# A change to a kernel

A Trainium2 kernel in raw Bass. Each change is traced through the code before it is run; then its result is given, and at the end why.

## The inputs

From the reference program:

~~~python
D_MODEL = 1024
BATCH = 1
SEQ = 256
DEPTH = 2
D_FF = 2816
CHUNK = 128
A_GROUPS = 8
A_GROUP_DIM = 128
A_WIDTH = A_GROUPS * A_GROUP_DIM
B_HEAD_DIM = 64
B_WIDTH = D_MODEL
B_HEADS = B_WIDTH // B_HEAD_DIM
DECAY_LORA = 64
AAA_LORA = 64
MV_LORA = 32
GATE_WIDTH = 2 * D_MODEL
SHIFT_WIDTH_FIRST = 3 * B_WIDTH + DECAY_LORA + AAA_LORA
SHIFT_WIDTH_REST = SHIFT_WIDTH_FIRST + MV_LORA
IN_WIDTH_FIRST = GATE_WIDTH + 2 * A_WIDTH + SHIFT_WIDTH_FIRST
IN_WIDTH_REST = GATE_WIDTH + 2 * A_WIDTH + SHIFT_WIDTH_REST
NORM_EPS = 1e-6
LN_EPS = 1e-5
GN_EPS = 64e-5
_first_inputs = first_inputs
_narrow_inputs = first_inputs
N_MIXERS = 2
HEAD_DIM = 64
FOX_HEADS = D_MODEL // HEAD_DIM
DIL_HEADS = D_MODEL // HEAD_DIM
DIL_CONFIGS = ((128, 1), (512, 4), (2048, 16))
N_DIL_GROUPS = len(DIL_CONFIGS)
ROPE_THETA = 500000.0
ROPE_DIM = HEAD_DIM // 4
Q_BLOCK = 128
EPS = 1e-6
MACARON_WEIGHT = 0.5
N_SUBLAYERS = 3
N_FOX_LAYERS = (DEPTH + 1) // 2
N_DIL_LAYERS = DEPTH // 2
def setup_inputs(seed=0):
    out = dict(first_inputs(seed))
    for name, value in second_inputs(seed + 1).items():
        if name != "x":
            out[name + "_2"] = value
    return out
def setup_inputs(seed=0):
    import zlib
    import numpy as np
    out = dict(_drawn_inputs(seed))
    spreads = {}
    factors = {'mod_b_2': 8.0,
     'norm_g_2': 8.0,
     'fox_b_f_2': 2.909,
     'fox_q_g_2': 8.0,
     'fox_k_g_2': 8.0,
     'dil_q_g_2': 8.0,
     'dil_k_g_2': 8.0}
    for name, (base, spread) in spreads.items():
        noise = np.random.default_rng([zlib.crc32(name.encode()), seed]).standard_normal(out[name].shape)
        drawn = base * np.exp(spread * noise) if base else spread * noise
        out[name] = __import__('jax').numpy.asarray(drawn.astype(out[name].dtype))
    for name, factor in factors.items():
        out[name] = (out[name] * factor).astype(out[name].dtype)
    return out
~~~

## The kernel

This version passes the check below. Parts that the changes do not touch are left out, as marked.

~~~python
import numpy as np
import concourse.bass as bass
from concourse import mybir
F32 = mybir.dt.float32
F32R = mybir.dt.float32r
I32 = mybir.dt.int32
I8 = mybir.dt.int8
ALU = mybir.AluOpType
ACT = mybir.ActivationFunctionType
AX = mybir.AxisListType
P = 128
T = 256
# ... lines 13 to 36 left out
COL = {}
_at = 0
for _l in range(2):
    for _name, _n in (("ffn1_norm", 8), ("mix_norm", 8), ("ffn2_norm", 8), ("ln_g", 8), ("ln_b", 8),
                      ("mu", 26), ("a0", 8), ("v0", 8), ("k_k", 8), ("k_a", 8), ("r_k", 8),
                      ("gn_g", 8), ("gn_b", 8)):
        COL[_name, _l] = _at
        _at += _n
for _name, _n in (("final_norm", 8), ("norm_g", 48), ("fox_g", 2), ("dil_g", 6)):
    COL[_name] = _at
    _at += _n
NCOLS = _at
# ... lines 49 to 77 left out
GROUP_STEPS = ({2: "mean", 4: "square", 6: "var", 7: "invert0", 8: "invert1", 9: "invert2", 10: "invert3"},
               {0: "root", 2: "scale", 4: "affine", 6: "bonus", 8: "high", 10: "rest"})
# ... lines 80 to 95 left out
def attention_steps(l):
# ... lines 97 to 99 left out
    def task(n, logits, exp, probs, values):
        after(logits, "logits", n)
        after(exp, "exp", n)
        after(exp, "scale", n)
# ... lines 104 to 109 left out
    if l == 0:
# ... lines 111 to 114 left out
        for s, (reduce, turn, first) in enumerate(((6, 8, 9), (12, 15, 16), (18, 20, 21), (22, 24, 25))):
# ... lines 116 to 138 left out
    order = ("values", "o", "probs", "turn", "logits", "copy", "gate", "gate_log", "gate_sum", "decay", "reduce", "exp",
             "scale", "root", "norm")
# ... lines 141 to 145 left out
        elif half in FILLS[l]:
# ... lines 147 to 162 left out
class Plan:
# ... lines 164 to 188 left out
    def load_units(self, count=1):
        for _ in range(count):
            n = sum(kind == "unit" for kind, _ in self.items)
# ... lines 192 to 197 left out
def make_plan():
# ... lines 199 to 209 left out
    for l in range(2):
        ffn(2 * l)
        p.stream(("mix", l), 37)
        for s in range(13):
            p.use(("shift", l, s), "dve")
# ... lines 215 to 240 left out
        for c, i, a, b in SOLVE:
# ... lines 242 to 270 left out
            if c == DT - 1:
                for n, steps in enumerate(PA_STEPS):
# ... lines 273 to 291 left out
    for l in range(2):
        ffn(4 + 2 * l)
        p.stream(("mix", 2 + l), (13, 36)[l])
# ... lines 295 to 322 left out
        elif i in (4, 6):
            p.load_units((13, 36)[(i - 4) // 2] + 4)
    p.load_units(p.units - sum(kind == "unit" for kind, _ in p.items))
# ... lines 326 to 332 left out
PLAN = make_plan()
def build_program(nc, src, out):
    sem = {}
    def signal(name):
        sem[name] = nc.alloc_semaphore(name)
        return sem[name]
# ... lines 339 to 355 left out
    cols = place("columns", [P, NCOLS])
# ... lines 357 to 364 left out
    state_scale = nc.alloc_sbuf_tensor_at("state_scale", [P, 3], F32, offset=pieces_at + 2112)
    arena = at[0] + (-at[0]) % 32
    KB = 1024
    def over(name, shape, kb, dt=F32):
        return place(name, shape, dt, where=arena + int(kb * KB))
    hidden = over("hidden_split", [P, FT, 2, T], 0, F32R)[:].rearrange("p c a t -> p a c t")
    silu = over("silu", [P, 3, T], 62)
    product = over("gated", [P, 3, T], 65)
    final_rstd = over("final_rstd", [P, T], 60.75)
    rough = over("rough_split", [P, 2, DT, T + 2], 44.25, F32R)
    units = over("unit_sums", [P, 3, 2, T], 68)
    unit_bias = over("unit_biases", [P, 3, 2], 60.5)
    r_ = over("r", [P, DT, T], 0)
    k_ = over("k", [P, DT, T], 8)
    v_ = over("v", [P, DT, T], 16)
    decay = over("decay", [P, NCH, D], 24)
    a_ = over("a", [P, DT, T], 32)
    kk = over("kk", [P, DT, T], 40)
    va = over("va_tokens", [P, NCH, D], 48)
    va_scratch = over("va_scratch", [P, NCH, D], 64)
    kkn = over("key_norms", [HEADS, T], 72)
    va_sum = over("va_sums", [P, NCH, 4], 104.25)
# ... lines 387 to 392 stand in the diff
    B = 78
    raw_shift = over("raw_shift", [P, 2, 2, T + 1], B)
    diff = over("diff", [P, 2, T], B + 4.0625)
    w2a2 = over("w2a2", [P, D], B + 6.0625)
    v2 = over("v2", [32, D], B + 10.0625)
    w0_b = over("w0_rows", [P, D], B + 14.0625)
    bs_b = over("bs_rows", [P, D], B + 18.0625)
    pair = over("pair", [P, 2, 2, T], 64)
    e_pos = nc.alloc_sbuf_tensor_at("exp_pos", [P, NCH, CH + 1], F32, offset=pieces_at)
    e_neg = nc.alloc_sbuf_tensor_at("exp_neg", [P, NCH, CH + 1], F32, offset=pieces_at + 1056)
    gbk = (over("scores_0", [P, 4, 4 * CH], 64), over("scores_1", [P, 4, 4 * CH], 72))
    tq = over("inverse_blocks", [P, 2, 2, 4, SUB], 80)
    q_full = over("inverse_t", [P, 2, 4, CH], 84)
    z_ = over("z", [P, 2, 4, SUB], 88)
    ar = over("alpha_rho", [P, 3, NCH, 2 * CH], 90)
    beta = over("beta", [P, NCH, CH], 100.125)
    kappa = over("kappa", [P, NCH, CH], 101.125)
    kbt = over("kappa_beta_tok", [P, 2, 2, P], 102.125)
    rh = nc.alloc_sbuf_tensor_at("rhs", [P, P], F32, offset=pieces_at + 2144)
    ut = nc.alloc_sbuf_tensor_at("u_tokens", [P, P], F32, offset=pieces_at + 2656)
    s0 = nc.alloc_sbuf_tensor_at("state", [P, P], F32, offset=pieces_at + 3168)
    ya_hi = over("ya_hi", [P, DT, T], 48, F32R)
# ... lines 415 to 457 left out
    def col(name, i=0, l=None):
        a = COL[name if l is None else (name, l)] + i
        return cols[:, a:a + 1]
# ... lines 461 to 470 left out
    small_loaded = signal("small_loaded")
    hi_ready = signal("hi_ready")
    lo_ready = signal("lo_ready")
    halves_used = signal("halves_used")
    lin_filled = signal("lin_filled")
    emptied = {"act": signal("emptied_by_act"), "dve": signal("emptied_by_dve")}
    x_normed = signal("x_normed")
    squared = signal("squared")
    piece_used = signal("piece_used")
    norm_summed = signal("norm_summed")
    dve_step = signal("dve_step")
    act_step = signal("act_step")
    var_ready = signal("var_ready")
    root_ready = signal("root_ready")
    h_temp_ready = signal("h_temp_ready")
    h_hi_ready = signal("h_hi_ready")
    h_ready = signal("h_ready")
    silu_ready = signal("silu_ready")
    rough_hi = signal("rough_hi")
    rough_ready = signal("rough_ready")
    unit_gated = signal("unit_gated")
# ... lines 492 to 497 stand in the diff
    hidden_ready = signal("hidden_ready")
    mod_summed = signal("mod_summed")
    c_ready = signal("c_ready")
    mixed = signal("mixed")
    tanh_ready = signal("tanh_ready")
    decay_ready = signal("decay_ready")
    v_done = signal("v_done")
    kk_scaled = signal("kk_scaled")
    rk_ready = signal("rk_ready")
    rk_used = signal("rk_used")
    kk_inverted = signal("kk_inverted")
    kk_rooted = signal("kk_rooted")
    va_mean = signal("va_mean")
    va_rooted = signal("va_rooted")
    va_scaled = signal("va_scaled")
    va_ready = signal("va_ready")
    ya_temp = signal("ya_temp")
    ya_hi_ready = signal("ya_hi_ready")
    ya_ready = signal("ya_ready")
    scaled = signal("scaled")
    group_squared = signal("group_squared")
# ... lines 519 to 583 left out
    for l in range(2):
        add_ffn(2 * l)
        add_units([("shift", l, s) for s in range(13)] + [("va", l, s) for s in range(4)]
# ... lines 587 to 599 left out
    ADDED = {n: 2 * i for i, n in enumerate((0, 1, 2, 3, 4, 5, 8, 9, 10, 11, 12))}
# ... lines 601 to 606 left out
    for b in range(2):
        for l in range(2):
            if b == 0:
                norm_pieces(3 * l)
                norm_pieces(3 * l + 1)
                for s in range(4):
                    SQUARED["kk", l, s] = len(SQUARED) + 1
                    PIECE["kk", l, s] = add_piece(("kksum", l) if s == 3 else None)
# ... lines 615 to 627 left out
    def wait_emptied(eng, key):
        _, engine, count = PLAN.uses[key]
        eng.wait_ge(emptied[engine], count)
# ... lines 631 to 635 left out
    MIX_AT = {m: 2 * PLAN.unit["mix", m] for m in range(4)}
# ... lines 637 to 656 left out
        return t.rearrange("p (i r) -> p i r", r=4) if n == 11 else t
    def gain_of(n, c):
        if n >= 7:
            return gain2[:, n - 7, c:c + 1]
        l, w = divmod(n, 3)
        return col(("ffn1_norm", "mix_norm", "ffn2_norm")[w], c, l)
    def shift_row(n):
        l, sub = divmod(n - 7, 3)
        at_ = 72 * l + 24 * sub
        return mod[:, at_:at_ + DT].unsqueeze(2).to_broadcast([P, DT, 2])
    def first_half_of(n):
        return MIX_AT[(1, 4, 8, 11).index(n)] if n in (1, 4, 8, 11) else FFN_AT[(0, 2, 3, 5, 7, 9, 10, 12).index(n)]
    def gated(eng, i, j):
        eng.wait_ge(unit_gated, FT * i + j + 1)
    FFN_OF = {ffn_norm(i): i for i in range(8)}
    def is_early(i, j):
        return j < EARLY_FFN and ffn_norm(i) in ROUGH
    LATE = [(i, j) for i in range(8) for j in range(FT) if not is_early(i, j)]
    def unit_banks(i, j):
        return (lin[:, 0:2, :] if i % 2 == 0 else sv[:, 0:2, :], sv[:, 2:4, :],
                sv[:, 0:2, :] if i % 2 == 0 else lin[:, 0:2, :])[j % 3]
    def down_banks(d):
# ... lines 679 to 684 stand in the diff
        if n == 0:
            eng.wait_ge(x_loaded[i], 16)
        else:
            wait_emptied(eng, (*X_FROM[n], i))
    with nc.Block() as block:
        @block.sync
        def _(sp):
            for i in range(4):
                sp.dma_start(x[:, 2 * i:2 * i + 2, :], src["x"][:, 2 * i:2 * i + 2, :]).then_inc(x_loaded[i], 16)
                if i == 0:
                    sp.dma_start(cols[:], src["cols"]).then_inc(cols_loaded, 16)
                    sp.dma_start(const[:, 0:FIRST_CONSTS], src["const"][:, 0:FIRST_CONSTS]).then_inc(mean_loaded, 16)
            issued = [0]
            def load(count):
                for n in range(issued[0], issued[0] + count):
                    if n >= RAW_SLOTS:
                        kind, m = PLAN.items[n - RAW_SLOTS]
                        if kind == "unit":
                            sp.wait_ge(lo_ready, 2 * m + 2)
                        else:
                            sp.wait_ge(mod_summed, 2 * m + 2)
# ... lines 706 to 725 left out
            for l in range(2):
                load_to(PLAN.unit["mix", l])
                small(l)
            load_to(PLAN.unit["mix", 2])
# ... lines 730 to 733 left out
            load_to(PLAN.unit["mix", 3])
# ... lines 735 to 745 left out
        def _(pool):
# ... lines 747 to 763 left out
        def _(act):
            steps = [0]
            next_half = [0]
            def link(ins):
                steps[0] += 1
                ins.then_inc(act_step, 1)
                act.wait_ge(act_step, steps[0])
            def keep_ahead(w, ahead=AHEAD):
                while next_half[0] <= min(w + ahead, HALVES - 1):
# ... lines 773 to 777 left out
                    nc.scalar.activation(split[:, n % SPLIT_SLOTS, 0, :],
                                         raw[:, item % RAW_SLOTS, (n % 2) * HALF * P:(n % 2 + 1) * HALF * P],
                                         ACT.Copy).then_inc(hi_ready, 1)
# ... lines 781 to 795 left out
            def norm(n):
# ... lines 797 to 811 left out
                if n == 3:
                    link(nc.scalar.activation(final_weight[:], cols[:, COL["final_norm"]:COL["final_norm"] + DT],
# ... lines 814 to 818 left out
            def norm_square(n, i):
# ... lines 820 to 825 left out
                for t in range(2):
                    c = 2 * i + t
                    ins = nc.scalar.activation(pieces[:, p % 2, t, :], x[:, c, :], ACT.Square,
                                               scale=final_weight[:, c:c + 1])
# ... lines 830 to 836 left out
            def rough_high(n, i):
                x_wait(act, n, i)
                if n >= 7 and i == 0:
                    act.wait_ge(gains_ready, n - 6)
                    nc.scalar.activation(rough[:, 0, :, T:T + 2], shift_row(n), ACT.Copy)
                for c in (2 * i, 2 * i + 1):
                    ins = nc.scalar.activation(rough[:, 0, c, 0:T], x[:, c, :], ACT.Copy, scale=gain_of(n, c))
                ins.then_inc(rough_hi, 1)
            def split_h(n):
                m = n if n < 6 else n - 1
                for s, tiles in enumerate(NORM_STEPS):
# ... lines 848 to 851 left out
                    if n < 6:
                        nc.scalar.activation(h[:, 0, c:c + len(tiles), :],
                                             pieces[:, c // 2 % 2, c % 2:c % 2 + len(tiles), :], ACT.Copy)\
# ... lines 855 to 860 left out
            def ffn(i):
                base = FFN_AT[i]
                norm(ffn_norm(i))
                for j in range(FT):
# ... lines 865 to 872 left out
                    if not early:
                        wait_filled(act, ("gu", i, j))
                        nc.scalar.activation(units[:, n % 3, :, :], unit_banks(i, j)[:, :, T:2 * T], ACT.Copy)\
# ... lines 876 to 878 left out
                    wait_emptied(act, ("gu", i, j))
                    bias = unit_bias[:, n % 3, 0:1] if early and ffn_norm(i) >= 7 else 0.0
                    nc.scalar.activation(silu[:, n % 3, :], units[:, n % 3, 0, :], ACT.Silu, bias=bias)\
                        .then_inc(silu_ready, 1)
                hidden_high(i, FT - 1)
                for d in range(4):
                    halves = down_halves(d)
                    keep_ahead(base + 2 * FT + halves[1])
                    early_square(("down", i), d)
                    keep_ahead(base + 2 * FT + halves[-1])
            def hidden_high(i, j):
                n = FT * i + j
                gated(act, i, j)
                nc.scalar.activation(hidden[:, 0, j, :], product[:, n % 3, :], ACT.Copy).then_inc(hidden_hi, 1)
            def rwkv(l):
                base = MIX_AT[l]
                norm(3 * l + 1)
                for s in range(13):
                    keep_ahead(base + 2 * s + 1)
                    n = 13 * l + s
                    if s >= EARLY_UNITS:
                        wait_filled(act, ("shift", l, s))
# ... lines 901 to 907 stand in the diff
                        key_square(l, s - 10)
                keep_ahead(base + 2 * 13 - 1)
                for s in range(4):
                    wait_emptied(act, ("z", l, s))
                    part = decay[:, s // 2, (s % 2) * 512:(s % 2 + 1) * 512]
                    nc.scalar.activation(part, part, ACT.Sigmoid).then_inc(decay_ready, 1)
                for s in range(4):
                    bank = wait_filled(act, ("a", l, s))
                    for i in range(2):
                        ins = nc.scalar.activation(a_[:, 2 * s + i, :], bank[:, i * T:(i + 1) * T], ACT.Sigmoid,
                                                   bias=col("a0", 2 * s + i, l))
                    ins.then_inc(emptied["act"], 1)
                if l:
                    for s in range(4):
                        bank = wait_filled(act, ("vr", l, s))
                        if s >= 2:
                            act.wait_ge(v_done, s - 1)
                        for i in range(2):
                            ins = nc.scalar.activation(pair[:, s % 2, i, :], bank[:, i * T:(i + 1) * T],
                                                       ACT.Sigmoid, bias=col("v0", 2 * s + i, l))
                        ins.then_inc(emptied["act"], 1)
                key_square(l, 2)
# ... lines 930 to 940 left out
                for s in range(4):
# ... lines 942 to 944 left out
                    if s == 3:
                        act.wait_ge(va_scaled, l + 1)
                        for j in range(NCH):
                            ins = nc.scalar.activation(va[:, j, :], va[:, j, :], ACT.Identity,
                                                       scale=va_stat[:, 2, j:j + 1], bias=va_stat[:, 3, j:j + 1])
# ... lines 950 to 953 left out
                    if s == 1:
# ... lines 955 to 959 left out
                        nc.scalar.activation(va_stat[:, 2, :], va_stat[:, 1, :], ACT.Sqrt, scale=1.0 / D,
# ... lines 961 to 963 left out
                for c, i, a, b in SOLVE:
# ... lines 965 to 973 left out
                    if c < 0 and i < 2:
                        wait_emptied(act, ("bonus", l, 3))
                        for s in (2 * i, 2 * i + 1):
                            bank = wait_filled(act, ("vt", l, s))
                            nc.scalar.activation(v_[:, 2 * s:2 * s + 2, :], pairs(bank), ACT.Copy)\
# ... lines 979 to 982 left out
                    if c < 0 and i == SGU_HIGH:
                        act.wait_ge(ya_temp, 4 * l + 4)
                        for n in range(4):
                            nc.scalar.activation(ya_hi[:, 2 * n:2 * n + 2, :], u_[:, 2 * n:2 * n + 2, :], ACT.Copy)\
# ... lines 987 to 1000 left out
                for s in range(4):
                    keep_ahead(proj + 8 + 2 * s + 1)
                    act.wait_ge(merged_ready, 4 * l + s + 1)
                    nc.scalar.activation(h[:, 0, 2 * s:2 * s + 2, :], merged[:, 2 * s:2 * s + 2, :], ACT.Copy)\
                        .then_inc(merged_hi, 1)
                    for m in VALUES_BACK[s] if l == 0 else ():
                        bank = wait_filled(act, ("vback", l, m))
                        nc.scalar.activation(v_first[:, 2 * m:2 * m + 2, :], pairs(bank), ACT.Copy)\
# ... lines 1009 to 1012 left out
            def key_square(l, s):
                act.wait_ge(kk_scaled, 4 * l + s + 1)
                square(("kk", l, s), kk[:, 2 * s:2 * s + 2, :])
            def group_norm(stage, l, s):
                w = slice(2 * s, 2 * s + 2)
                if stage == "square":
                    wait_emptied(act, ("gmean", l, s))
                    nc.scalar.activation(k_[:, w, :], r_[:, w, :], ACT.Square).then_inc(group_squared, 1)
                elif stage == "root":
                    root(k_[:, w, :], k_[:, w, :])
                elif stage == "high":
                    act.wait_ge(yb_temp, 4 * l + s + 1)
                    nc.scalar.activation(yb_hi[:, w, :], r_[:, w, :], ACT.Copy).then_inc(yb_hi_ready, 1)
            def solve(stage, l, c):
# ... lines 1027 to 1030 left out
                if stage == "cum":
# ... lines 1032 to 1036 left out
                    nc.scalar.activation(e_neg[:], cum, ACT.Exp, scale=-1.0).then_inc(emptied["act"], 1)
                elif stage == "score0":
                    bank = wait_filled(act, ("kbt", l, c))
                    nc.scalar.activation(kbt[:, b, :, :], bank[:, 0:2 * P].rearrange("p (a t) -> p a t", a=2),
                                         ACT.Copy).then_inc(emptied["act"], 1)
                elif stage == "zlast":
                    act.wait_ge(z_done[b], 6 * n + 6)
                    nc.scalar.activation(z_[0:SUB, b, :, :], zlast_bank[0:SUB], ACT.Copy).then_inc(z_ready[b], 1)
                    act.wait_ge(t_ready[b], 6 * n + 6)
                    nc.scalar.activation(q_full[SUB:CH, b, :, 0:SUB], tq[SUB:CH, b, 1, :, :], ACT.Copy)
                    for hh in range(2):
                        ins = nc.scalar.activation(q_full[0:SUB, b, 2 * hh:2 * hh + 2, SUB:CH],
                                                   tq[0:SUB, b, 1, 2 * (1 - hh):2 * (2 - hh), :], ACT.Copy)
                    ins.then_inc(q_copied[b], 1)
                elif stage[0] == "z":
                    act.wait_ge(z_done[b], 6 * n + int(stage[1]) + 1)
                    nc.scalar.activation(z_[:, b, :, :], z_bank, ACT.Copy).then_inc(z_ready[b], 1)
                elif stage == "y":
                    bank = wait_filled(act, ("y", l, c))
                    nc.scalar.activation(r_[:, c, :], bank[:, 0:T], ACT.Copy).then_inc(emptied["act"], 1)
            def attention(l):
# ... lines 1058 to 1064 left out
                for step, n in ATTENTION[l]:
# ... lines 1066 to 1075 left out
                    elif step == "root":
# ... lines 1077 to 1080 left out
                        nc.scalar.activation(qk_rs[:, m % 2, :], qk_ms[:, m % 2, :], ACT.Sqrt, scale=1.0 / HD,
                                             bias=c_("norm_eps")).then_inc(qk_rooted, 1)
                    elif step == "turn":
# ... lines 1084 to 1087 left out
                        for i in range(2):
                            gain = col("fox_g", i) if l == 0 else col("dil_g", 2 * g + i)
                            ins = nc.scalar.activation(qk[:, s % 2, g, i, :, :], sv[:, 2 + i, :], ACT.Copy, scale=gain)
                        ins.then_inc(turn_read, 1)
                    elif step == "exp":
# ... lines 1093 to 1096 left out
                        for hh in range(2):
                            lg = logits[:, n % 2, hh, 0:w]
                            ins = nc.scalar.activation(lg, lg, ACT.Exp, scale=HD ** -0.5, bias=st[:, 2 + hh:3 + hh],
                                                       accum_out=st[:, 4 + hh:5 + hh])
                        ins.then_inc(probs_ready, 1)
                    elif step == "probs":
# ... lines 1103 to 1107 left out
                        nc.scalar.activation(pt[:, n % 2, :, 0:w], sv[:, 2:4, 0:w], ACT.Copy).then_inc(turn_read, 1)
                    elif step == "o":
                        act.wait_ge(values_done, TASKS * l + 2 * n + 2)
                        nc.scalar.activation(o_hi[:, n, :], o_bank, ACT.Copy).then_inc(o_hi_ready, 1)
# ... lines 1112 to 1114 left out
            def copy_tile(l, n):
# ... lines 1116 to 1119 left out
                if kind == "v":
                    if s >= 2:
                        act.wait_ge(values_done, TASKS * l + 4 * (s - 1))
                    nc.scalar.activation(vtok[:, s % 2, g, :, :], bank, ACT.Copy).then_inc(emptied["act"], 1)
# ... lines 1124 to 1130 left out
                nc.scalar.activation(qk_tok[:, m % 2, i, :], bank, ACT.Copy).then_inc(emptied["act"], 1)
# ... lines 1132 to 1147 left out
        def _(dve):
# ... lines 1149 to 1151 left out
            def link(ins):
                steps[0] += 1
                ins.then_inc(dve_step, 1)
                dve.wait_ge(dve_step, steps[0])
            def keep_ahead(w, ahead=AHEAD):
                while next_half[0] <= min(w + ahead, HALVES - 1):
# ... lines 1158 to 1160 left out
                    V.tensor_tensor(split[:, n % SPLIT_SLOTS, 1, :],
                                    raw[:, item % RAW_SLOTS, (n % 2) * HALF * P:(n % 2 + 1) * HALF * P],
                                    split[:, n % SPLIT_SLOTS, 0, :].bitcast(F32), ALU.subtract).then_inc(lo_ready, 1)
# ... lines 1164 to 1167 left out
            def rough_rest(n, i):
                x_wait(dve, n, i)
                dve.wait_ge(rough_hi, 4 * ROUGH.index(n) + i + 1)
                if n >= 7 and i == 0:
                    V.tensor_tensor(rough[:, 1, :, T:T + 2], shift_row(n), rough[:, 0, :, T:T + 2].bitcast(F32),
                                    ALU.subtract)
                for c in (2 * i, 2 * i + 1):
                    ins = V.scalar_tensor_tensor(rough[:, 1, c, 0:T], x[:, c, :], gain_of(n, c),
                                                 rough[:, 0, c, 0:T].bitcast(F32), ALU.mult, ALU.subtract)
# ... lines 1177 to 1183 left out
            def add_squares(n, i):
# ... lines 1185 to 1188 left out
                V.tensor_tensor(pieces[:, a, :, :], pieces[:, a, :, :], pieces[:, b, :, :], ALU.add)\
                    .then_inc(squares_added, 1)
            def norm(n):
# ... lines 1192 to 1205 left out
                for s, tiles in enumerate(NORM_STEPS):
# ... lines 1207 to 1222 left out
                    if n < 6:
                        V.tensor_tensor(h[:, 1, c:c + len(tiles), :],
                                        pieces[:, c // 2 % 2, c % 2:c % 2 + len(tiles), :],
                                        h[:, 0, c:c + len(tiles), :].bitcast(F32), ALU.subtract).then_inc(h_ready, 1)
                    else:
                        for c in tiles:
                            ins = V.scalar_tensor_tensor(h_out(n, 1, c), h_in(n, pieces[:, c // 2 % 2, c % 2, :]),
                                                         shift_of(n, c), h_out(n, 0, c).bitcast(F32),
                                                         ALU.add, ALU.subtract)
# ... lines 1232 to 1241 left out
            def mod_dot(m, t):
# ... lines 1243 to 1249 left out
                V.tensor_tensor_reduce(out=w, in0=w, in1=c_rows[:], scale=1.0, scalar=mod[:, n:n + 1], op0=ALU.mult,
                                       op1=ALU.add, accum_out=mod[:, n:n + 1]).then_inc(mod_summed, 1)
            def hidden_rest(i, j):
                n = FT * i + j
                dve.wait_ge(hidden_hi, n + 1)
                V.tensor_tensor(hidden[:, 1, j, :], product[:, n % 3, :], hidden[:, 0, j, :].bitcast(F32),
                                ALU.subtract).then_inc(hidden_ready, 1)
            def ffn(i):
                base = FFN_AT[i]
                norm(ffn_norm(i))
                for j in range(FT):
# ... lines 1261 to 1267 left out
                    elif not early:
                        dve.wait_ge(rest_copied, LATE.index((i, j)) + 1)
                        V.tensor_tensor(units[:, n % 3, :, :], unit_banks(i, j)[:, :, 0:T], units[:, n % 3, :, :],
                                        ALU.add)\
# ... lines 1272 to 1280 left out
                    if i == 4 and 4 < j <= 4 + DT:
                        c = j - 5
                        V.scalar_tensor_tensor(x[:, c, :], x[:, c, :], col("final_norm", c), final_rstd[:],
# ... lines 1284 to 1289 left out
                    if early and ffn_norm(i) >= 7:
                        V.scalar_tensor_tensor(product[:, n % 3, :], units[:, n % 3, 1, :], unit_bias[:, n % 3, 1:2],
                                               silu[:, n % 3, :], ALU.add, ALU.mult).then_inc(unit_gated, 1)
                    else:
                        V.tensor_tensor(product[:, n % 3, :], silu[:, n % 3, :], units[:, n % 3, 1, :], ALU.mult)\
                            .then_inc(unit_gated, 1)
                hidden_rest(i, FT - 1)
                if i == 4:
                    dve.wait_ge(x_normed, DT)
                for d in range(4):
                    for n, w in enumerate(down_halves(d)):
                        keep_ahead(base + 2 * FT + w)
                        if n == 2:
                            early_rest(("down", i), d)
                        if i < MOD_NETWORKS and n < 2:
                            mod_dot(MOD_AT["ffn", i, MOD_FFN + d], n)
                    residual(("down", i, d), 2 * d, 0.5 if i < 4 else None, (i - 4) // 2 * 3 + (i - 4) % 2 * 2)
            def first_unit(i, j):
                wait_filled(dve, ("gu", i, j))
                banks, n = unit_banks(i, j), FT * i + j
                if ffn_norm(i) >= 7:
                    V.tensor_copy(unit_bias[:, n % 3, :].unsqueeze(2), banks[:, :, T:T + 1])
# ... lines 1312 to 1317 stand in the diff
                    for part in range(2):
                        both = down_banks(key[2])[:, :, part * T:(part + 1) * T]
                        if factor is not None:
                            ins = V.scalar_tensor_tensor(x[:, c:c + 2, :], both, factor, x[:, c:c + 2, :],
                                                         ALU.mult, ALU.add)
                        else:
                            for i in range(2):
                                ins = V.scalar_tensor_tensor(x[:, c + i, :], both[:, i, :],
                                                             gate2[:, which, c + i:c + i + 1], x[:, c + i, :],
                                                             ALU.mult, ALU.add)
                        if part == 0:
                            link(ins)
                    ins.then_inc(emptied["dve"], 1)
                elif factor is not None:
                    V.scalar_tensor_tensor(x[:, c:c + 2, :], bank, factor, x[:, c:c + 2, :], ALU.mult, ALU.add)\
                        .then_inc(emptied["dve"], 1)
                else:
                    for i in range(2):
                        o, add = x[:, c + i, :], bank[:, i, :]
                        if key[0:2] == ("out", 3):
                            o, add = o.rearrange("p (i r) -> p r i", r=4), add.rearrange("p (r i) -> p r i", r=4)
                        ins = V.scalar_tensor_tensor(o, add, gate2[:, which, c + i:c + i + 1], o, ALU.mult, ALU.add)
                    ins.then_inc(emptied["dve"], 1)
            def rwkv(l):
# ... lines 1342 to 1347 stand in the diff
                    if s < EARLY_UNITS:
                        bank = wait_filled(dve, ("shift", l, s))
                        V.tensor_tensor(raw_shift[:, n % 2, :, 1:T + 1], pairs(bank), wide(rstd[:], 2), ALU.mult)\
                            .then_inc(emptied["dve"], 1)
                    else:
                        wait_filled(dve, ("shift", l, s))
# ... lines 1354 to 1379 stand in the diff
                    wait_filled(dve, ("z", l, s))
                    V.tensor_tensor(decay[:, s // 2, (s % 2) * 512:(s % 2 + 1) * 512], z_bank_of(l, s),
                                    w0_b[:, (s % 2) * 512:(s % 2 + 1) * 512], ALU.add).then_inc(emptied["dve"], 1)
                if l:
                    for s in range(4):
                        wait_emptied(dve, ("vr", l, s))
                        vs = v_[:, 2 * s:2 * s + 2, :]
                        link(V.tensor_tensor(diff[:], v_first[:, 2 * s:2 * s + 2, :], vs, ALU.subtract))
                        link(V.tensor_tensor(diff[:], diff[:], pair[:, s % 2, :, :], ALU.mult))
                        V.tensor_tensor(vs, vs, diff[:], ALU.add).then_inc(v_done, 1)
                        dve.wait_ge(v_done, s + 1)
                link(V.tensor_scalar(ln_b1024[:], cols[:, COL["ln_b", l]:COL["ln_b", l] + DT], float(D), None, ALU.mult))
                a0 = COL["k_a", l]
                link(V.tensor_scalar(one_less_ka[:, l, :], cols[:, a0:a0 + DT], -1.0, 1.0, ALU.mult, ALU.add))
                keep_ahead(base + 2 * 13 + 1)
                bank = wait_filled(dve, ("kksum", l))
                V.tensor_scalar(kkn[:], bank[0:HEADS, 0:T], 1e-24, None, ALU.max).then_inc(emptied["dve"], 1)
                wait_emptied(dve, ("kksum", l))
                V.reciprocal(kkn[:], kkn[:]).then_inc(kk_inverted, 1)
                keep_ahead(base + 2 * 14 + 1)
                wait_emptied(dve, ("a", l, 3))
                keys_of(l, 0)
# ... lines 1402 to 1412 left out
                link(V.tensor_reduce(va_stat[:, 0, :], va_sum[:], AX.X, ALU.add))
# ... lines 1414 to 1420 left out
                for n in range(2):
                    bank = wait_filled(dve, ("wsum", l, n))
                    for g in range(4 * n, 4 * n + 4):
                        t = slice(g * CH, (g + 1) * CH)
                        ins = V.scalar_tensor_tensor(bs_b[:, t], bank[:, (g % 4) * CH:(g % 4 + 1) * CH],
                                                     ln_b1024[:, g:g + 1], bs_b[:, t], ALU.mult, ALU.add)
# ... lines 1427 to 1468 left out
                group_norm("scale", l, 3)
# ... lines 1470 to 1476 left out
                for s in range(4):
# ... lines 1478 to 1483 left out
                    V.tensor_tensor(diff[:], pairs(bank), gate_sig[:, 1, w, :], ALU.mult).then_inc(emptied["dve"], 1)
# ... lines 1485 to 1487 left out
                    V.tensor_tensor(merged[:, w, :], merged[:, w, :], diff[:], ALU.add).then_inc(merged_ready, 1)
# ... lines 1489 to 1495 left out
            def merged_rest(l, s):
                w = slice(2 * s, 2 * s + 2)
                dve.wait_ge(merged_hi, 4 * l + s + 1)
                V.tensor_tensor(h[:, 1, w, :], merged[:, w, :], h[:, 0, w, :].bitcast(F32), ALU.subtract)\
# ... lines 1500 to 1506 left out
            def group_norm(stage, l, s):
                w = slice(2 * s, 2 * s + 2)
                o = k_[:, w, :]
                if stage == "mean":
                    wait_emptied(dve, ("y", l, 2 * s + 1))
                    bank = wait_filled(dve, ("gmean", l, s))
                    V.scalar_tensor_tensor(r_[:, w, :], pairs(bank), -1.0 / HD, r_[:, w, :], ALU.mult, ALU.add)\
                        .then_inc(emptied["dve"], 1)
                elif stage == "var":
                    bank = wait_filled(dve, ("gvar", l, s))
                    V.tensor_scalar(o, pairs(bank), 1.0 / HD, GN_EPS, ALU.mult, ALU.add).then_inc(emptied["dve"], 1)
                elif stage[:6] == "invert":
# ... lines 1519 to 1521 left out
                    part = k_[:, 2 * s + n // 2, n % 2 * CH:(n % 2 + 1) * CH]
# ... lines 1523 to 1526 left out
                elif stage == "scale":
                    root_wait()
                    link(V.tensor_tensor(r_[:, w, :], r_[:, w, :], o, ALU.mult))
                elif stage == "affine":
                    for c in (2 * s, 2 * s + 1):
                        link(V.tensor_scalar(r_[:, c, :], r_[:, c, :], col("gn_g", c, l), col("gn_b", c, l),
                                             ALU.mult, ALU.add))
                elif stage == "bonus":
                    V.tensor_tensor(r_[:, w, :], r_[:, w, :], bonus[:, w, :], ALU.add).then_inc(yb_temp, 1)
                elif stage == "rest":
                    dve.wait_ge(yb_hi_ready, 4 * l + s + 1)
                    V.tensor_tensor(yb_lo[:, w, :], r_[:, w, :], yb_hi[:, w, :].bitcast(F32), ALU.subtract)\
                        .then_inc(yb_ready, 1)
            def unit_keys(l, s):
                w = slice(2 * s, 2 * s + 2)
                bank = wait_filled(dve, ("kkb", l, s))
                V.tensor_tensor(kk[:, w, :], kk[:, w, :], pairs(bank), ALU.mult).then_inc(emptied["dve"], 1)
                wait_emptied(dve, ("kkb", l, s))
                V.scalar_tensor_tensor(a_[:, w, :], kk[:, w, :], -1.0, a_[:, w, :], ALU.mult, ALU.mult)
            def first_key(l, s):
                for c in (2 * s, 2 * s + 1):
                    ins = V.scalar_tensor_tensor(bonus[:, c, :], r_[:, c, :], col("r_k", c, l), k_[:, c, :],
                                                 ALU.mult, ALU.mult)
                ins.then_inc(rk_ready, 1)
            def spatial(i, l):
                if i == SGU_STEP:
                    for s in range(4):
                        bank = wait_filled(dve, ("sgu", l, s))
                        for g in (2 * s, 2 * s + 1):
                            ins = V.scalar_tensor_tensor(
                                va[:, :, g * CH:(g + 1) * CH],
                                bank[:, g % 2 * T:(g % 2 + 1) * T].rearrange("p (j t) -> p j t", j=NCH),
                                col("ln_g", g, l), wide(bs_b[:, g * CH:(g + 1) * CH], 2), ALU.mult, ALU.add)
# ... lines 1560 to 1571 left out
            def keys_of(l, s):
                for c in (2 * s, 2 * s + 1):
                    link(V.tensor_scalar(diff[:, c % 2, :], a_[:, c, :], col("k_a", c, l),
                                         one_less_ka[:, l, c:c + 1], ALU.mult, ALU.add))
                    link(V.tensor_tensor(k_[:, c, :], k_[:, c, :], diff[:, c % 2, :], ALU.mult))
            def spatial_rest(l, s):
                w = slice(2 * s, 2 * s + 2)
                dve.wait_ge(ya_hi_ready, 4 * l + s + 1)
                V.tensor_tensor(ya_lo[:, w, :], u_[:, w, :], ya_hi[:, w, :].bitcast(F32), ALU.subtract)\
                    .then_inc(ya_ready, 1)
            def bonus_of(l, s):
                bank = wait_filled(dve, ("bonus", l, s))
                w = slice(2 * s, 2 * s + 2)
                V.tensor_tensor(bonus[:, w, :], pairs(bank), v_[:, w, :], ALU.mult).then_inc(emptied["dve"], 1)
            def solve(stage, l, c):
# ... lines 1587 to 1591 left out
                if stage == "cum_a":
# ... lines 1593 to 1595 left out
                    for sub in range(2):
                        t = slice(SUB * sub, SUB * (sub + 1))
                        V.tensor_tensor(ar[:, c % 3, :, SUB * (1 - sub):SUB * (2 - sub)], in_chunks(kk)[:, :, t],
                                        e_pos[:, :, t], ALU.mult)
                    V.tensor_tensor(ar[:, c % 3, :, CH:2 * CH], in_chunks(r_), e_pos[:, :, 1:CH + 1], ALU.mult)
                elif stage == "cum_b":
                    neg_incl = e_neg[:, :, 1:CH + 1]
                    for o, t in ((kappa, k_), (beta, a_)):
# ... lines 1604 to 1649 left out
            def attention(l):
# ... lines 1651 to 1653 left out
                if l:
# ... lines 1655 to 1661 left out
                    link(V.tensor_scalar(cos[:], ang[:], 1.0 / two_pi, 12582912.0, ALU.mult, ALU.add))
                    link(V.tensor_scalar(cos[:], cos[:], -12582912.0, None, ALU.add))
                    for part in (c1, c2, c3):
                        link(V.scalar_tensor_tensor(ang[:], cos[:], -part, ang[:], ALU.mult, ALU.add))
# ... lines 1666 to 1669 left out
                    V.tensor_scalar(cos[:], cos[:], -1.0, float(np.pi / 2), ALU.mult, ALU.add).then_inc(angle_ready, 1)
# ... lines 1671 to 1681 left out
                for step, n in ATTENTION[l]:
# ... lines 1683 to 1686 left out
                    elif step == "gate":
                        bank = wait_filled(dve, ("tile", 0, 0))[:, 0:NCH * HEADS].rearrange("p (j n) -> p j n", j=NCH)
                        V.tensor_tensor(ls[:], bank, wide(bf_b[:], NCH), ALU.add).then_inc(emptied["dve"], 1)
# ... lines 1690 to 1692 left out
                    elif step == "gate_sum":
                        link(V.tensor_scalar(ls[:], ls[:], 0.0, None, ALU.min))
                        dve.wait_ge(fexp, 2)
                        for hh in range(2):
                            ins = V.tensor_tensor(ls_row[:, :, 64 * hh:64 * hh + HEADS], ls[:], ls_t[:], ALU.subtract)
# ... lines 1698 to 1701 left out
                    elif step == "reduce":
                        m = BATCHES[0] * l + n
                        dve.wait_ge(qk_squared, 2 * m + 2)
                        V.tensor_reduce(qk_ms[:, m % 2, :], qk_squares[:].rearrange("p i (a t) -> p (i a) t", t=HD),
                                        AX.X, ALU.add).then_inc(reduced, 1)
# ... lines 1707 to 1710 left out
                    elif step == "scale":
# ... lines 1712 to 1719 left out
                    elif step == "o":
                        dve.wait_ge(o_hi_ready, DT * l + n + 1)
                        V.tensor_tensor(o_lo[:, n, :], o_bank, o_hi[:, n, :].bitcast(F32), ALU.subtract)\
# ... lines 1723 to 1727 left out
            def unit_vectors(l, n):
# ... lines 1729 to 1736 left out
                if l:
# ... lines 1738 to 1744 left out
                    ins = V.tensor_tensor(t[:, :, :, 0:16], turned_cos[:], turned_sin[:], ALU.add)
                ins.then_inc(qk_ready, 1)
            def largest(l, n):
# ... lines 1748 to 1754 left out
                V.tensor_tensor(lg, sv[:, 0:2, 0:w], wide(amask[:, at_:at_ + w], 2), ALU.add).then_inc(logits_read, 1)
# ... lines 1756 to 1758 left out
            def modulate(*subs):
                for w in subs:
                    a = 24 * w
                    g = COL["norm_g"] + 8 * w
                    dve.wait_ge(mod_summed, a + 24)
                    link(V.tensor_scalar(gain2[:, w, :], mod[:, a + 8:a + 16], 1.0, None, ALU.add))
                    link(V.tensor_tensor(gain2[:, w, :], gain2[:, w, :], cols[:, g:g + 8], ALU.mult))
                    if w == 0:
                        f = COL["final_norm"]
                        link(V.tensor_tensor(gain2[:, w, :], gain2[:, w, :], cols[:, f:f + 8], ALU.mult))
# ... lines 1769 to 1786 left out
        def _(pe):
# ... lines 1788 to 1960 left out
            def rwkv(l):
                base = MIX_AT[l]
                norm(3 * l + 1)
                for s in range(13):
                    if s < EARLY_UNITS:
                        first_tiles(base + 2 * s, ("shift", l, s), 3 * l + 1, s)
                    else:
                        wait_emptied(pe, ("shift", l, s - 2) if s > EARLY_UNITS + 1 else ("down", 2 * l, 3))
# ... lines 1969 to 1972 left out
                for s in range(4):
                    j = s // 2
                    wait_emptied(pe, ("shift", l, 11 if s < 2 else 1))
                    M(z_bank_of(l, s), lora[0:64, 0, j * CH:(j + 1) * CH], w2a2[0:64, (s % 2) * 512:(s % 2 + 1) * 512],
                      start=True, stop=True).then_inc(lin_filled, 1)
                for s in range(4):
                    bank = bank_for(("a", l, s)) if s else lin[:, PLAN.uses["a", l, 0][0] % 3, :]
                    for i in range(2):
                        c = 2 * s + i
                        ins = M(bank[:, i * T:(i + 1) * T], w2a2[64:128, c * P:(c + 1) * P], lora[64:128, 0, :],
                                start=True, stop=True)
                    ins.then_inc(lin_filled, 1)
                if l:
                    for s in range(4):
                        bank = bank_for(("vr", l, s))
                        for i in range(2):
                            c = 2 * s + i
                            ins = M(bank[:, i * T:(i + 1) * T], v2[0:32, c * P:(c + 1) * P], lora[0:32, 1, :],
# ... lines 1991 to 2028 left out
                for c, i, a, b in SOLVE:
# ... lines 2030 to 2038 left out
                    if c < 0 and i < 2:
                        for s in (2 * i, 2 * i + 1):
                            transposes(("vt", l, s), v_)
# ... lines 2042 to 2045 left out
                    if c == DT - 1:
                        for n, steps in enumerate(PA_STEPS):
# ... lines 2048 to 2068 left out
                for s in range(1, 4):
                    if s > 1:
                        two_tiles(proj + 8 + 2 * s, ("pb", l, s), (YB, YB))
                    for m in VALUES_BACK[s] if l == 0 else ():
                        transposes(("vback", l, m), v_)
# ... lines 2074 to 2092 left out
            def key_sums(l, bank, pairs_):
                for s in pairs_:
                    p = PIECE["kk", l, s]
                    pe.wait_ge(squared, SQUARED["kk", l, s])
# ... lines 2097 to 2110 left out
            def group_norm(stage, l, s):
                w = slice(2 * s, 2 * s + 2)
                if stage == "mean":
                    bank = bank_for(("gmean", l, s))
                    wait_emptied(pe, ("y", l, 2 * s + 1))
                    M(bank, head_w, r_[:, w, :], start=True, stop=True).then_inc(lin_filled, 1)
                elif stage == "var":
                    bank = bank_for(("gvar", l, s))
                    pe.wait_ge(group_squared, 4 * l + s + 1)
                    M(bank, head_w, k_[:, w, :], start=True, stop=True).then_inc(lin_filled, 1)
            def solve(stage, l, c):
# ... lines 2122 to 2129 left out
                v_tok = lambda j, hh: v_[:, c, j * CH + 64 * hh:j * CH + 64 * hh + 64]
# ... lines 2131 to 2136 left out
                elif stage[:5] == "score":
                    j = int(stage[5])
                    if j == 0:
                        pe.wait_ge(scaled, q + 1)
                        bank = bank_for(("kbt", l, c))
                        for a, t in enumerate((kappa, beta)):
# ... lines 2143 to 2145 left out
                    for a, t in enumerate((beta, kappa)):
# ... lines 2147 to 2204 left out
                elif stage == "st":
                    pe.wait_ge(rec_dve, 5 * q + 2)
                    M(b4[:, 2 * P:3 * P], kbt[:, b, 0, :], v_[:, c, 0:P], start=True, stop=False)
# ... lines 2208 to 2342 left out
            def values_of(l, n):
# ... lines 2344 to 2353 left out
                for b, (g, i) in enumerate(blocks):
# ... lines 2355 to 2368 left out
def constants():
# ... lines 2370 to 2389 left out
    for s, m in enumerate(LEVELS):
# ... lines 2391 to 2411 left out
def kernel(**inputs):
# ... lines 2413 to 2458 left out
    cols = np.zeros((P, NCOLS), np.float32)
    def put(key, v):
        n = v.shape[-1] // P
        cols[:, COL[key]:COL[key] + n] = column(v)
    for l in range(2):
        for name, key in (("ffn1_norm",) * 2, ("mix_norm",) * 2, ("ffn2_norm",) * 2, ("ln_g", "sgu_ln_g"),
                          ("ln_b", "sgu_ln_b"), ("a0", "rwkv_a0"), ("k_k", "rwkv_k_k"), ("k_a", "rwkv_k_a"),
# ... lines 2466 to 2468 left out
        mu = a["mu_first"] if l == 0 else a["mu_rest"][0]
        put(("mu", l), np.concatenate([mu, np.zeros(26 * P - mu.shape[0], mu.dtype)]))
# ... lines 2471 to 2479 left out
    arrays = {
# ... lines 2481 to 2485 left out
        "cols": cols,
# ... lines 2487 to 2505 left out
~~~

## The check

Each version is built for the chip and then run in the instruction-level simulator with its race detector on. The run must end, and the outputs must be finite and agree with the reference within bounds. A version can fail by a data race, a semaphore race, a deadlock, NaN or inf, wrong values, a read of memory that it has not written, or a refusal by the build. The simulator fills memory that was never written with NaN and refuses most reads of bytes that still belong to an earlier tile.

## Change 1, to the kernel above

~~~diff
--- before.py
+++ after.py
@@ -387,6 +387,7 @@
     va_stat = over("va_stats", [P, 4, NCH], 104.3125)
     ln_b1024 = over("ln_b_1024", [P, DT], 104.375)
     u_ = over("u", [P, DT, T], 56)
+    one_less_mu = over("one_less_mu", [P, 26], 66)
     bonus = v_first
     lora = over("lora", [P, 2, T], 72)
     ws_t = over("spatial_t", [P, DT, CH], 74)
@@ -492,6 +493,8 @@
     gains_ready = signal("gains_ready")
     rest_copied = signal("rest_copied")
     shift_copied = signal("shift_copied")
+    kept_ready = signal("kept_ready")
+    less_ready = signal("less_ready")
     squares_added = signal("squares_added")
     final_rooted = signal("final_rooted")
     hidden_hi = signal("hidden_hi")
@@ -679,6 +682,13 @@
         return sv[:, 2 - 2 * (d % 2):4 - 2 * (d % 2), :]
     def shift_banks(s):
         return sv[:, 2 * (s % 2):2 * (s % 2) + 2, :]
+    def mix_out(s):
+        if s == 0:
+            return [(lora[:, 0, :], 24), (lora[:, 1, :], 25)]
+        if s < 9:
+            return [(r_[:, s - 1, :], s - 1), (k_[:, s - 1, :], 8 + s - 1)]
+        c = 2 * (s - 9)
+        return [(v_[:, c, :], 16 + c), (v_[:, c + 1, :], 17 + c)]
     def z_bank_of(l, s):
         return sv[:, 2 + s, :] if s < 2 else lin[:, PLAN.uses["z", l, s][0] % 3, :]
     def x_wait(eng, n, i):
@@ -901,7 +911,15 @@
                         act.wait_ge(mixed, n - 1)
                         nc.scalar.activation(raw_shift[:, n % 2, :, 1:T + 1], shift_banks(s)[:, :, T:2 * T], ACT.Copy)\
                             .then_inc(shift_copied, 1)
-                    if s == 1:
+                    if s == 0:
+                        act.wait_ge(less_ready, l + 1)
+                    wait_emptied(act, ("shift", l, s))
+                    act.wait_ge(mixed, n)
+                    for i, (_, m) in enumerate(mix_out(s)):
+                        ins = nc.scalar.activation(diff[:, i, :], raw_shift[:, n % 2, i, 1:T + 1], ACT.Copy,
+                                                   scale=one_less_mu[:, m:m + 1])
+                    ins.then_inc(kept_ready, 1)
+                    if s == 2:
                         act.wait_ge(mixed, 13 * l + 1)
                         nc.scalar.activation(lora[0:64, 0, :], lora[0:64, 0, :], ACT.Tanh).then_inc(tanh_ready, 1)
                     if s in (10, 11):
@@ -1312,6 +1330,18 @@
                 V.tensor_tensor(units[:, n % 3, :, :], banks[:, :, 0:T], wide(rstd[:], 2), ALU.mult)\
                     .then_inc(emptied["dve"], 1)
                 wait_emptied(dve, ("gu", i, j))
+            def mix(l, s):
+                n = 13 * l + s
+                wait_emptied(dve, ("shift", l, s))
+                dve.wait_ge(kept_ready, n + 1)
+                for i, (o, m) in enumerate(mix_out(s)):
+                    ins = V.scalar_tensor_tensor(o, raw_shift[:, n % 2, i, 0:T], col("mu", m, l), diff[:, i, :],
+                                                 ALU.mult, ALU.add)
+                ins.then_inc(mixed, 1)
+                if s >= 9:
+                    for c in (2 * s - 18, 2 * s - 17):
+                        ins = V.tensor_scalar(kk[:, c, :], k_[:, c, :], col("k_k", c, l), None, ALU.mult)
+                    ins.then_inc(kk_scaled, 1)
             def residual(key, c, factor, which):
                 bank = pairs(wait_filled(dve, key))
                 if key[0] == "down":
@@ -1342,6 +1372,9 @@
                 base = MIX_AT[l]
                 norm(3 * l + 1)
                 link(V.memset(raw_shift[:, :, :, 0:1], 0.0))
+                mu = COL["mu", l]
+                V.tensor_scalar(one_less_mu[:], cols[:, mu:mu + 26], -1.0, 1.0, ALU.mult, ALU.add)\
+                    .then_inc(less_ready, 1)
                 for s in range(13):
                     keep_ahead(base + 2 * s + 1)
                     n = 13 * l + s
@@ -1354,26 +1387,9 @@
                         dve.wait_ge(shift_copied, (13 - EARLY_UNITS) * l + s - EARLY_UNITS + 1)
                         V.tensor_tensor(raw_shift[:, n % 2, :, 1:T + 1], shift_banks(s)[:, :, 0:T],
                                         raw_shift[:, n % 2, :, 1:T + 1], ALU.add).then_inc(emptied["dve"], 1)
-                    wait_emptied(dve, ("shift", l, s))
-                    if n:
-                        dve.wait_ge(mixed, n)
-                    b = raw_shift[:, n % 2, :, :]
-                    link(V.tensor_tensor(diff[:], b[:, :, 0:T], b[:, :, 1:T + 1], ALU.subtract))
-                    if s == 0:
-                        dst = [(lora[:, 0, :], 24), (lora[:, 1, :], 25)]
-                    elif s < 9:
-                        dst = [(r_[:, s - 1, :], s - 1), (k_[:, s - 1, :], 8 + s - 1)]
-                    else:
-                        c = 2 * (s - 9)
-                        dst = [(v_[:, c, :], 16 + c), (v_[:, c + 1, :], 17 + c)]
-                    for i, (o, m) in enumerate(dst):
-                        ins = V.scalar_tensor_tensor(o, diff[:, i, :], col("mu", m, l), b[:, i, 1:T + 1],
-                                                     ALU.mult, ALU.add)
-                    ins.then_inc(mixed, 1)
-                    if s >= 9:
-                        for c in (2 * s - 18, 2 * s - 17):
-                            ins = V.tensor_scalar(kk[:, c, :], k_[:, c, :], col("k_k", c, l), None, ALU.mult)
-                        ins.then_inc(kk_scaled, 1)
+                    if s:
+                        mix(l, s - 1)
+                mix(l, 12)
                 dve.wait_ge(mixed, 13 * l + 13)
                 dve.wait_ge(small_loaded, 80 * (l + 1))
                 for s in range(4):
~~~

### Trace

1. The diff, hunk by hunk.
   - Placement: `one_less_mu` `[P, 26]` F32, 104 bytes per partition, at arena 66 KB.
   - Signals: new `kept_ready` and `less_ready`.
   - Helper: `mix_out(s)` lists destination slices and mu columns.
   - ACT `rwkv`: per shift it waits `less_ready` (s = 0), `("shift", l, s)` emptied and `mixed` >= n, writes `diff` from `raw_shift` scaled by `one_less_mu`, and raises `kept_ready`. The tanh moves from s = 1 to s = 2.
   - DVE helper `mix(l, s)`: waits emptied and `kept_ready`, writes the destinations, `mixed`, `kk` and `kk_scaled`.
   - DVE `rwkv`: writes `one_less_mu` and raises `less_ready`.
   - DVE loop: the inline mix goes, `mix(l, s - 1)` runs one trip late, and `mix(l, 12)` follows the loop.

2. Arithmetic. The old result was `(prev - cur) * mu + cur`. The new one is `prev * mu + cur * (1 - mu)`, with `prev` from `0:T` and `cur` from `1:T + 1`. `V.tensor_scalar(one_less_mu[:], ..., -1.0, 1.0, ALU.mult, ALU.add)` gives 1 - mu over 26 columns. `mix_out` uses 24 and 25 at s = 0, 0 and 8 at s = 1, 7 and 15 at s = 8, 16 and 17 at s = 9, and 22 and 23 at s = 12: the removed table exactly. The difference is rounding only.

3. Operand legality. `ACT.Copy` with a `[P, 1]` scale is already the form of `rough_high`. Source, destination and scale are F32 SBUF from partition 0, shapes `[128, 256]`. The `scalar_tensor_tensor` has two SBUF tensors starting in the same quadrant, so the different-quadrant hang in the Trainium skill's VectorE page does not arise.

4. Does 66 KB hold something alive? The 104 bytes occupy 66 to about 66.1.
   - `product` covers 65 to 68. DVE writes `one_less_mu` after `norm(3 * l + 1)`. The last ACT reader of `product` is `hidden_high(i, FT - 1)`, and DVE's `hidden_rest` waits `hidden_hi` at n + 1 first. DVE's own last `product` read precedes the residuals, whose filled banks depend on `hidden`.
   - `silu` ends at 65, `units` starts at 68, `u_` ends at 64, and `rough` ends at 60.375.
   - `va_scratch`, `pair` and `gbk[0]` cover the bytes. `pair` is written by ACT in the `vr` loop, after all 13 trips. A DVE write to the others comes after `mix(l, 12)`, which waits for the last `kept_ready`; an ACT one comes after `wait_emptied(act, ("z", l, s))`, a count that DVE raises after `mix(l, 12)`, and the whole ACT loop is printed.

   Some placements and the pool block are left out; no conflict is visible among the printed ones.

5. First write and read of `one_less_mu`. ACT waits `less_ready` >= 1 for l = 0 and >= 2 for l = 1; DVE raises it once per layer. DVE's rewrite for l = 1 follows the `kept_ready` >= 13 wait in `mix(0, 12)`, which proves ACT's layer-0 reads finished.

6. First trips by hand, l = 0.
   - DVE s = 0 empties the bank into `raw_shift` slot 0; there is no mix.
   - ACT s = 0 waits that emptied count and `mixed` >= 0, writes `diff`, `kept_ready` = 1.
   - DVE s = 1 fills slot 1, then `mix(0, 0)` waits `kept_ready` >= 1 and makes `mixed` = 1.
   - ACT s = 1 waits emptied(1), then `mixed` >= 1, and overwrites `diff`, giving `kept_ready` = 2.
   - DVE s = 2 fills slot 0, and `mix(0, 1)` waits 2.

   The single `diff` buffer is therefore rewritten only after its previous reader completed.

7. Middle trip, s = 10. ACT copies the `T:2 * T` half of the banks into slot 0 after `mixed` >= 9, meaning unit 8, the slot's last user, is mixed. DVE adds after `shift_copied`, then runs `mix(0, 9)`, for which ACT already gave `kept_ready` = 10 in its s = 9 trip. ACT waits `mixed` >= 10, which is `mix(0, 9)`, and proceeds. `key_square(l, 0)` wants `kk_scaled` >= 1, raised by that same `mix(0, 9)`. At s = 11 it wants 2, from `mix(0, 10)`. Neither waits forward.

8. Last trip. ACT s = 12 needs emptied(12) and `mixed` >= 12, both from DVE's s = 12 trip; it raises `kept_ready` to 13, and `mix(0, 12)` uses it. At l = 1, s = 0, `mixed` >= 13 is already true. DVE gives 13 per layer, so `dve.wait_ge(mixed, 13 * l + 13)` is met.

9. Can `keep_ahead` close a cycle? DVE trip s needs ACT's high halves of the same trip. ACT reaches them after its trip s - 1, which needs emptied(s - 1) and `mix(l, s - 2)`; both lie in DVE's trip s - 1. For s > `EARLY_UNITS` + 1, PE waits on emptied(s - 2), earlier still. No cycle appears.

10. Which waits left with the removed block? `dve.wait_ge(mixed, n)` guarded the `k_` reads for `kk`. The skill's VectorE page warns that its drain does not make a same-engine read-after-write safe. In `mix(l, 9)`, `k_[:, 0:2]` come from mixes 1 and 2. `kept_ready` >= n + 1 is raised by an ACT instruction issued after `act.wait_ge(mixed, n)`, so all earlier mixes have completed. At s = 12, chunks 6 and 7 came from mixes 7 and 8, covered likewise. The old `link` on `diff` is replaced by `kept_ready`.

11. `raw_shift` reuse on early units. DVE writes slot s % 2 directly; where there is a mix s - 2, it was read one trip earlier. ACT's read of that slot is closed by the `kept_ready` wait in that mix. DVE's own mixing reads from the layer before are closed by `dve.wait_ge(mixed, 13 * l + 13)`. Also, any new half that `keep_ahead` handles in trip s is produced by ACT after it waited `mixed` >= n - 1, which covers mix s - 2. `EARLY_UNITS` is left out. For later units the `mixed` >= n - 1 wait before ACT's copy orders it outright. The RAW on a freshly written slot is closed by `wait_emptied(dve, ("shift", l, s))`.

12. Tanh. At s = 2 ACT has already waited `mixed` >= 13l + 2, so `lora` from mix 0 is complete. `tanh_ready` still rises once per layer, ahead of the `z` matmuls.

13. Other `diff` users. The `vr` and `keys_of` writes on DVE come after `mix(l, 12)` and the `mixed` wait, so ACT's writes are finished. ACT's first `diff` write in layer 1 follows an emptied count raised by DVE long after its layer-0 merge reads. The `emptied["dve"]` sequence is unaltered, since `mix` raises none.

14. Weighing. Values match, the handshake advances one trip at a time, and no cycle shows. The riskiest new access is ACT's write of the single `diff` buffer, closed by `act.wait_ge(mixed, n)`. The residual risks are the early `raw_shift` reuse and unseen tenants at 66 KB. The forecast is a pass.

Verdict before the run: it passes the check (chance of passing: 83 in 100).

### Result

The version passed the check.

## Why change 1 passed

A near version failed with a data race:

~~~text
RaceCondition: Single-core race (core 0)
WRITE(one_less_mu_87) without proper synchronization with prior op READ(rough_split_71) which is PE instruction #1179, but this WRITE is only synchronized with PE instructions through #1144.
Prior Instruction I-14045 :  PE Matmult out=[dt.float32@linear_banks_set+256:[[1536, 128], [1, 256]]] in=[dt.float32r@rough_split_71_set+2838:[[4128, 128], [1, 256]], dt.float32r@split_halves_50_set+2432:[[8192, 128], [1, 128]]] start_tensor_calc=False stop_tensor_calc=False tile_size=(128, 128) tile_position=(0, 0) 
[cut]
~~~

From that version to this one:

~~~diff
--- before.py
+++ after.py
@@ -388,5 +388,5 @@
     ln_b1024 = over("ln_b_1024", [P, DT], 104.375)
     u_ = over("u", [P, DT, T], 56)
-    one_less_mu = over("one_less_mu", [P, 26], 56)
+    one_less_mu = over("one_less_mu", [P, 26], 66)
     bonus = v_first
     lora = over("lora", [P, 2, T], 72)
~~~

The easiest break is where `one_less_mu` lives. It is written by DVE straight after `norm(3 * l + 1)`, while PE may still be reading `rough` for the norm's early tiles. The line that keeps this right is `over("one_less_mu", [P, 26], 66)`.

The near version put it at 56 KB. `rough_split` starts at 44.25 KB and holds 2 x 8 x 258 x 4 = 16512 bytes, so it ends at 60.375 KB. 56 KB is element 3008 of its 4128-element row, so the 26 columns take 3008 to 3033. The message names a PE read at 2838 for 256 elements, 2838 to 3093, which covers them. It says the write was synchronized with PE only through #1144, while the read is #1179. The reading matmul is likely one of the early shift tiles; `first_tiles` is not printed.

At 66 KB the write falls in the second slot of `product` (65 to 68 KB). Its readers are finished: `hidden_rest` waits `hidden_hi`, and the residuals wait for banks that depend on `hidden`. The rule, from the message, is that a write over another tensor's bytes needs an ordering with its last reader.

Within the mixing, `kept_ready` and `mixed` hand the single `diff` buffer back and forth.

The trace in hindsight. The forecast was right. Step 4 decided it: it listed the tenants at 66 KB, with `rough` correctly ending at 60.375, and closed `product` by `hidden_hi` and the filled banks. Steps 6 to 8 and 10 closed the `diff` and `kk` orderings; their counts hold. Step 11 names `raw_shift` slot `s % 2`, but the code indexes it by `n % 2`, which is the other slot in layer 1; units s and s - 2 still share a slot.

Step 4 admitted left-out placements. Step 9's PE wait is printed only for later units, and step 11 argued the early units with `EARLY_UNITS` left out. The pass settles these doubts for the simulator only; a chip was not run.

To carry over. When a change places a new small buffer over shared bytes, compute its byte range against every tenant and check that the writing engine is ordered after each tenant's last reads and writes, PE included.
